# A change to a kernel

A Trainium2 kernel in Tile. Each change is traced through the code before it is run; then its result is given, and at the end why.

## The inputs

From the reference program:

~~~python
D_MODEL = 1024
BATCH = 1
SEQ = 512
DEPTH = 2
GRID_W = 64
CTX_LEN = 256
HEAD_DIM = 64
A_HEADS = 8
A_KV_HEADS = 2
A_WINDOW = 128
A_BLOCK = 128
B_HEADS = 8
NA_ROWS = 8
NA_COLS = 16
QA_W = A_HEADS * HEAD_DIM
KVA_W = A_KV_HEADS * HEAD_DIM
QKVB_W = B_HEADS * HEAD_DIM
EVEN_SPLITS = (QA_W, QA_W + KVA_W, QA_W + 2 * KVA_W, QA_W + 2 * KVA_W + QKVB_W, QA_W + 2 * KVA_W + 2 * QKVB_W)
EVEN_IN = QA_W + 2 * KVA_W + 3 * QKVB_W
EVEN_OUT = (A_HEADS + B_HEADS) * HEAD_DIM
C_HEADS = 16
C_Q_RANK = 384
C_KV_RANK = 256
C_NOPE = 64
C_ROPE = 32
C_V = 64
C_IN = C_Q_RANK + C_KV_RANK + C_ROPE
C_OUT = C_HEADS * C_V
Q_BLOCK = 128
D_FF = 4 * D_MODEL
N_EVEN = (DEPTH + 1) // 2
N_ODD = DEPTH // 2
ROPE_THETA = 10000.0
NORM_EPS = 1e-6
NEG_INF = -1e30
kernel_name = 'hybrid_prefix_dit_block'
~~~

The reference program's inputs, by name, type and shape:

~~~text
x: float32 [1, 512, 1024]
c: float32 [1, 1024]
ctx: float32 [1, 256, 1024]
c_ctx: float32 [1024]
ada_w: float32 [2, 1024, 6144]
ada_b: float32 [2, 6144]
norm_mix: float32 [2, 1024]
norm_mlp: float32 [2, 1024]
mlp_w1: float32 [2, 1024, 4096]
mlp_w2: float32 [2, 4096, 1024]
e_w_in: float32 [1, 1024, 2304]
e_w_out: float32 [1, 1024, 1024]
a_q_norm: float32 [1, 64]
a_k_norm: float32 [1, 64]
a_sink: float32 [1, 8]
b_q_norm: float32 [1, 64]
b_k_norm: float32 [1, 64]
b_rpb: float32 [1, 8, 15, 31]
o_w_in: float32 [1, 1024, 672]
o_qa_norm: float32 [1, 384]
o_kva_norm: float32 [1, 256]
o_w_uq: float32 [1, 384, 1536]
o_w_ukv: float32 [1, 256, 2048]
o_qn_nope: float32 [1, 64]
o_qn_rope: float32 [1, 32]
o_kn_nope: float32 [1, 64]
o_kn_rope: float32 [1, 32]
o_w_out: float32 [1, 1024, 1024]
~~~

## The kernel

This version passes the check below. Parts that the changes do not touch are left out, as marked.

~~~python
from collections import defaultdict
from contextlib import ExitStack
import numpy as np
import concourse.bass as bass
import concourse.tile as tile
from concourse import mybir
from concourse._compat import with_exitstack
F32 = mybir.dt.float32
F32R = mybir.dt.float32r
BF16 = mybir.dt.bfloat16
AF = mybir.ActivationFunctionType
ALU = mybir.AluOpType
AX = mybir.AxisListType
NL = 512
NCX = 256
NT = NL + NCX
EPS = 1e-6
RPB_PAD = 24
SEG = ((0, NL), (NL, NCX))
WCOLS = 1024
UNITS0_OF = {"kva": 0, "qa01": 1, "qa23": 2, "kqb0": 3, "kqb1": 4, "kqb2": 5, "kqb3": 6}
class Clock:
    LAG = {("pe", "act"): 0.2, ("pe", "dve"): 0.2, ("act", "pe"): 0.25, ("dve", "pe"): 0.25, ("pool", "pe"): 0.2,
           ("pool", "dve"): 0.08, ("dma", "pe"): 0.0, (None, "pe"): 0.0}
    def __init__(self):
        self.t = defaultdict(float)
        self._done = defaultdict(lambda: (0.0, None))
        self._used = defaultdict(lambda: (0.0, None))
# ... lines 29 to 39 left out
    def done(self, a, eng="pe"):
# ... lines 41 to 92 left out
class Engine:
    def __init__(self, eng, name, clock):
        self.eng, self.name, self.clock = eng, name, clock
# ... lines 96 to 102 left out
class Ring:
    def __init__(self, clock, pool, tags, shape, dtype=F32):
        self.clock, self.pool, self.shape, self.dtype = clock, pool, shape, dtype
        self.free = [(0.0, t) for t in tags]
        self.held = {}
    def ready(self):
        return min(self.free)[0] if self.free else None
    def need(self, n):
        return Need(self, n)
    def get(self, name, shape=None, dtype=None):
        slot = min(self.free)
        self.free.remove(slot)
        t = self.pool.tile(list(shape or self.shape), dtype or self.dtype, tag=slot[1], bufs=1, name=name)
        self.clock.set_done(t, slot[0], None)
        self.clock.set_used(t, slot[0], None)
        self.held[t.tensor.name] = slot[1]
        return t
    def put(self, t):
        n = t.tensor.name
        self.free.append((self.clock.used(t), self.held.pop(n)))
class Need:
    def __init__(self, ring, n):
        self.ring, self.n = ring, n
# ... lines 126 to 128 left out
class Slots:
    def __init__(self, tiles):
        self.free = list(tiles)
        self.gone = []
    def drop(self, t):
        self.gone.append(t)
        self.free = [f for f in self.free if f is not t]
    def ready(self):
        return 0.0 if self.free else None
    def get(self):
        return self.free.pop(0)
    def put(self, t):
        if not any(t is g for g in self.gone):
            self.free.append(t)
def weave(clock, streams):
    live = []
# ... lines 145 to 212 left out
):
    nc = tc.nc
    ctx.enter_context(tc.manual_schedule())
    ck = Clock()
# ... lines 217 to 223 left out
    wp = ctx.enter_context(tc.tile_pool(name="wp", bufs=1))
    sm = ctx.enter_context(tc.tile_pool(name="sm", bufs=4))
    pp = ctx.enter_context(tc.tile_pool(name="pp", bufs=1, space=bass.MemoryType.PSUM))
# ... lines 227 to 230 left out
    def banks(*ids):
        return Ring(ck, pp, [f"b{i}" for i in ids], [128, 512])
# ... lines 233 to 276 left out
    class Weights:
        def __init__(self, seq):
            self.seq, self.at = seq, 0
            self.raws = ring(wp, "raw", 3, [128, WCOLS])
            self.his = ring(wp, "wh", 3, [128, WCOLS], F32R)
            self.los = ring(wp, "wl", 3, [128, WCOLS], F32R)
            self.loaded, self.split = [], []
            self.spare = 0
# ... lines 285 to 292 left out
        def pump(self, force=False):
            while self.loaded and self.his.ready() is not None and (
                    force or ck.done(self.loaded[0][0]) <= ck.t["pe"]):
# ... lines 296 to 303 left out
        def take(self, name):
            if not self.split:
                self.load()
                self.pump(True)
            w = self.split.pop(0)
            assert w[2] == name, (w[2], name)
            self.pump()
            return w[0:2]
        def release(self, w):
            self.his.put(w[0])
            self.los.put(w[1])
            self.pump()
    def pick(n, psum):
        a = ck.t["act"] + 0.19 + n / 1200
        d = ck.t["dve"] + 0.07 + n / (960 if psum else 1920)
        return act if a < d else dve
    def copy(dst, src, psum=True):
        e = pick(src.free_size(), psum)
        if e is act:
# ... lines 323 to 325 left out
    def pick2(n):
        d = ck.t["dve"] + 0.07 + n / 960
        p = ck.t["pool"] + 0.3 + 2.3 * n / 1000
# ... lines 329 to 332 left out
    def hi_of(dst, src, g=None):
        e = pick(src.free_size(), True)
        if e is act:
            act.activation(dst, src, AF.Copy, scale=1.0 if g is None else g)
        elif g is None:
# ... lines 338 to 340 left out
    def lo_of(dst, src, hi, g=None):
        if g is None:
# ... lines 343 to 345 left out
    def tile8(wt):
        wh, wl = wt
        return lambda k: (wh[:, k * 128:(k + 1) * 128], wl[:, k * 128:(k + 1) * 128])
    def mm3(ps, w, a, first, last):
        wh, wl = w
        ah, al = a
        mm(ps, wh, ah, start=first, stop=False)
        mm(ps, wh, al, start=False, stop=False)
        mm(ps, wl, ah, start=False, stop=last)
    def cols(hl, t0, n):
        h, l = hl
        return lambda k: (h[:, k, t0:t0 + n], l[:, k, t0:t0 + n])
    def gemm(ps, w, a, kt=8):
        for k in range(kt):
            mm3(ps, w(k), a(k), k == 0, k == kt - 1)
    def mm3t(ps, a, w, first, last):
        wh, wl = w
        ah, al = a
        mm(ps, ah, wh, start=first, stop=False)
        mm(ps, ah, wl, start=False, stop=False)
        mm(ps, al, wh, start=False, stop=last)
    UNITS0 = ["kva", "qa01", "qa23"] + [x for i in range(4) for x in (f"kqb{i}", f"vb{i}")]
    seq = []
    for i, u in enumerate(UNITS0):
        if u[0] == "v":
            seq.append((e_w_v[int(u[2])], u))
        else:
            seq += [(e_w_in[UNITS0_OF[u], j], f"{u}_{j}") for j in range(2)]
    seq += [(e_w_out[m], f"eo{m}") for m in range(8)]
    def mlp_seq(layer):
        for c in range(4):
            for f in range(8):
                yield mlp_w1[layer, c * 8 + f], f"w1_{layer}_{c}_{f}"
# ... lines 379 to 388 stand in the diff
    sT = cp.tile([128, 8, 32], F32, name="sT")
    mod = [cp.tile([128, 48, 2], F32, name=f"mod{i}") for i in range(2)]
    def silu():
        dve.memset(sT, 0.0)
        e_c = sm.tile([128, 8, 2], F32, tag="ec", bufs=1, name="e_c")
        act.activation(e_c, cc_sb, AF.Exp, scale=-1.0)
        dve.tensor_scalar(e_c, e_c, 1.0, None, op0=ALU.add)
# ... lines 396 to 398 left out
    def ada_load(ring_, layer, j, e, k):
        raw = ring_.get(f"ada_raw{layer}{j}{e}{k}", [128, 4, 256])
        src = ada_w[layer, k * 128:(k + 1) * 128, j * 2048:(j + 1) * 2048]
# ... lines 402 to 407 left out
    def ada_finish(ps, mring, rows_, layer, j):
        row = rows_.get(f"ada_row{layer}{j}", [128, 512])
        copy(row, ps)
        yield [row, mring]
        pt = mring.get(f"ada_pt{layer}{j}", [128, 4, 128])
# ... lines 413 to 415 left out
        for cond in range(2):
            dve.tensor_tensor(
                mod[layer][:, 16 * j:16 * j + 16, cond].rearrange("p (g c) -> p g c", g=4),
                pt.rearrange("p c (g o) -> p o g c", g=4)[:, cond],
                adab_sb[:, layer, 16 * j:16 * j + 16].rearrange("p (g c) -> p g c", g=4),
                op=ALU.add,
            )
        mring.put(pt)
    def ada_stream(bank, mring, rows_, parts):
        steps = [(layer, j, e, k) for layer, j in parts for e in range(2) for k in range(8)]
        W.spare = 1
        yield [W.raws]
        nxt = ada_load(W.raws, *steps[0])
        ps = None
        for i, (layer, j, e, k) in enumerate(steps):
            raw = nxt
            yield [raw] + ([bank] if ps is None else [])
            if ps is None:
                ps = bank.get(f"ada_ps{layer}{j}")
            ada_mm(ps, e, k, raw)
            W.raws.put(raw)
            if i + 1 < len(steps):
                nxt = ada_load(W.raws, *steps[i + 1])
            if k == 7 and e == 1:
                yield [rows_]
                yield from ada_finish(ps, mring, rows_, layer, j)
                bank.put(ps)
                ps = None
        W.spare = 0
        W.load()
    def coefs(layer, which):
        a = cp.tile([128, 8, 2], F32, name=f"coef{layer}{which}")
        sc = mod[layer][:, 24 * which + 8:24 * which + 16, :]
        for cond in range(2):
            dve.scalar_tensor_tensor(
                a[:, :, cond], sc[:, :, cond], 1.0, norms_sb[:, which, layer, :],
                op0=ALU.add, op1=ALU.mult)
        return a, mod[layer][:, 24 * which:24 * which + 8, :]
    def gate(layer, which):
        return mod[layer][:, 24 * which + 16:24 * which + 24, :]
# ... lines 456 to 471 left out
    def run(g):
        for _ in g:
            pass
# ... lines 475 to 478 left out
    def spread(r, y, t0, n, p=(0, 128)):
        for t in range(n // 128):
            c = t0 // 128 + t
            mm(r[p[0]:p[1], t * 128:(t + 1) * 128], y[:, c:c + 1].to_broadcast([128, p[1] - p[0]]), ident,
               start=True, stop=True, skip_group_check=True)
    class Fold:
        def __init__(self, mring, xt, T, cf, tags, name):
            self.x, self.T, self.cf, self.name, self.mring = xt, T, cf, name, mring
            self.hh = area(tags[0]).tile([128, 8, T + 2], F32R, tag=tags[0], name=f"hh_{name}")
            self.hl = area(tags[1]).tile([128, 8, T + 2], F32R, tag=tags[1], name=f"hl_{name}")
            b = cf[1]
            copy(self.hh[:, :, NL:NL + 2], b, False)
            dve.tensor_tensor(self.hl[:, :, NL:NL + 2], b, self.hh[:, :, NL:NL + 2].bitcast(F32), op=ALU.subtract)
            self.parts = [(0, 0, NL, 0)] + ([(1, NL, NCX, NL + 2)] if T == NT else [])
        def put(self, k):
            a = self.cf[0]
            for si, t0, n, c0 in self.parts:
                act.activation(self.hh[:, k, c0:c0 + n], self.x[:, k, t0:t0 + n], AF.Copy, scale=a[:, k, si:si + 1])
                dve.scalar_tensor_tensor(self.hl[:, k, c0:c0 + n], self.x[:, k, t0:t0 + n], a[:, k, si:si + 1],
                                         self.hh[:, k, c0:c0 + n].bitcast(F32), op0=ALU.mult, op1=ALU.subtract)
            sq = sqs().get(f"nsq_{self.name}{k}")
            act.activation(sq[:, 0:self.T], self.x[:, k, 0:self.T], AF.Square)
            if k == 0:
                self.acc = sq
            elif k < 7:
                pool.tensor_tensor(self.acc[:, 0:self.T], self.acc[:, 0:self.T], sq[:, 0:self.T], op=ALU.add)
                sqs().put(sq)
            else:
                self.last = sq
        def stat(self):
            nb = self.T // 128
            st = self.mring.get(f"nst_{self.name}", [128, 16])
            for i, sq in enumerate((self.acc, self.last)):
                stats(st, sq, i, 2, nb)
                sqs().put(sq)
            box = []
            run(rsq([(st[:, 0:nb], 0, 1.0 / 1024)], nb, self.name, box))
            self.mring.put(st)
            self.r = qgs().get(f"fr_{self.name}")
            return box[0]
        def spread(self, y):
            for si, t0, n, _ in self.parts:
                r = self.mring.get(f"nr_{self.name}{si}")
                spread(r, y, t0, n)
                copy(self.r[:, t0:t0 + n], r[:, 0:n])
                self.mring.put(r)
        def free(self):
            qgs().put(self.r)
        def segs(self):
# ... lines 528 to 530 left out
        def evac(self, ps, seg, dst, box):
            _, _, parts, sh = seg
            if sh is not None:
                b = sm.tile([128, 2], F32, tag="bs", bufs=6, name=f"bs_{ps.tensor.name}")
                dve.tensor_copy(b, ps[:, sh:sh + 2])
                box.append(b)
            for si, t0, n, o in parts:
                dve.tensor_tensor(dst[:, t0:t0 + n], ps[:, o:o + n], self.r[:, t0:t0 + n], op=ALU.mult)
    class Half:
        def __init__(self, name, emit, locs, chunks, dst, ready, sdone=None, vdone=None, sink=None):
            self.name, self.emit, self.locs, self.chunks, self.dst, self.ready = name, emit, locs, chunks, dst, ready
            self.sdone, self.vdone, self.sink = sdone or (lambda: None), vdone or (lambda: None), sink
            self.vready = lambda: True
            self.scored = 0
            self.p = [None, None]
    class LazyV:
        def __init__(self, f):
            self.f = f
        def __getitem__(self, h):
            return self.f(h)
    def scores(halves, S, P, sums, h, turn):
        for i, hf in enumerate(halves):
# ... lines 553 to 586 left out
            S.put(c)
            for s, b, w, _ in loc:
                act.activation(p[:, b, 256:256 + w], s, AF.Exp, bias=nm[:, b:b + 1],
                               accum_out=hf.sums[:, 1, h, b:b + 1])
            for l in ls:
                S.put(l)
# ... lines 593 to 595 left out
            hf.two = bool(loc) or sink is not None
# ... lines 597 to 599 left out
    def values(halves, M, O, P, PT, RB, sums):
        for hf in halves:
# ... lines 602 to 605 left out
            def pv(ci):
                kn, v, b0, nb, _ = hf.chunks[ci]
# ... lines 608 to 611 left out
                PT.put(pts.pop(ci))
            for ci in range(nch):
                kn, v, b0, nb, cs = hf.chunks[ci]
                w = nb * 128
                yield [M, PT] + hf.p
# ... lines 617 to 621 left out
                pts[ci] = PT.get(f"pt_{hf.name}{ci}")
                copy(pts[ci][0:kn, 0:2 * w], pt[0:kn, 0:2 * w])
                M.put(pt)
                if ci == nch - 1:
                    for p in hf.p:
                        P.put(p)
                if ci:
                    yield [pts[ci - 1]] + ([O] if o is None else [])
                    if o is None:
                        o = O.get(f"o_{hf.name}")
# ... lines 632 to 646 left out
            yield [RB]
            rb = RB.get(f"rb_{hf.name}")
# ... lines 649 to 651 left out
            RB.put(rb)
            O.put(o)
            hf.vdone()
    def gemms(jobs, M):
        for job in jobs:
            yield [job.ready]
            yield from job.gemm(M)
            job.done = True
    def preps(jobs, M):
        for job in jobs:
            yield [lambda: job.done or job.early]
            yield from job.prep(M)
            job.prepped = True
    def finishes(jobs, M):
        for job in jobs:
            yield [lambda: job.prepped]
            yield from job.finish(M)
    class Job:
        def __init__(self, name, ready=None):
            self.name, self.ready = name, ready or (lambda: True)
            self.done, self.early, self.prepped = False, False, False
        def prep(self, M):
            yield from ()
    class Wide(Job):
# ... lines 676 to 681 stand in the diff
            w = tile8(wt)
            for i, seg in enumerate(self.segs):
                t0, n = seg[0], seg[1]
                a = cols(self.a, t0, n)
                yield [M, wt[0], wt[1], self.a[0], self.a[1]]
                ps = M.get(f"g_{self.name}{t0}")
                for k in range(8):
                    mm3(ps[:, 0:n], w(k), a(k), k == 0, k == 7)
                    if k < 7:
                        yield []
                if i == len(self.segs) - 1:
                    W.release(wt)
                self.evac(ps, seg)
                M.put(ps)
    GCUTS = [(0, 64), (64, 128), (192, 128), (320, 128), (448, 64), (512, 128), (640, 128)]
    def square(dst, src):
        n = src.free_size()
        if ck.t["act"] + 0.19 + n / 1200 < ck.t["pool"] + 0.3 + 2.3 * n / 1000:
# ... lines 700 to 712 left out
    def mixer0(hh, hl, ap, oT):
        S, O, M, A = banks(0, 1, 2), banks(3), banks(4, 5, 6), banks(7)
        P = ring(ap, "P", 3, [128, 2, 648])
        PT = ring(ap, "PT", 3, [128, 512])
        RB = ring(ap, "rb", 1, [128, 256])
        SU = ring(ap, "su", 3, [128, 2, 2, 2])
        QK = ring(ap, "s", 10, [128, NT], F32R)
        RAW = ring(ap, "ur", 5, [128, 2, 256])
        SQ = ring(ap, "usq", 2, [128, 512])
        VT = ring(ap, "vt", 1, [128, NT])
# ... lines 723 to 736 left out
        jobs, halves, named, finished = [], [], {}, []
        ha = lambda k, b: (hh[:, k, b * 128:(b + 1) * 128], hl[:, k, b * 128:(b + 1) * 128])
        class Unit(Job):
            def __init__(self, name, tiles):
                super().__init__(name)
                self.early = True
                self.tiles = tiles
                self.normed = [t for t in tiles if t[0] != "v"]
                self.cw = 128 * len(self.normed)
                self.r, self.out = [], {}
            def weights(self, wt):
                return lambda k: tuple(x[:, (k % 4) * 256:(k % 4 + 1) * 256] for x in wt[k // 4])
            def gemm(self, M):
                wt = [W.take(f"{self.name}_{j}") for j in range(2)]
                w = self.weights(wt)
                for b in range(3):
                    yield [M, RAW, wt[0][1], wt[1][1]]
                    ps = M.get(f"g_{self.name}{b}", [128, 2, 256])
                    for i in range(2):
                        for k in range(8):
                            mm3t(ps[:, i, :], ha(k, 2 * b + i), w(k), k == 0, k == 7)
                            if b == 2 and i == 1 and k == 3:
                                W.release(wt[0])
                            if k % 2 and not (i == 1 and k == 7):
                                yield []
                    if b == 2:
                        W.release(wt[1])
                    self.evac(b, [ps[:, i, :] for i in range(2)], ps)
                    M.put(ps)
            def evac(self, b, parts, whole=None):
                r = RAW.get(f"ur_{self.name}{b}", [128, 2, self.cw])
                if self.cw == 256 and whole is not None:
                    copy(r, whole)
                elif whole is not None:
                    copy(r, whole[:, :, 0:128])
                    copy(va[:, 2 * b:2 * b + 2, :], whole[:, :, 128:256])
                else:
                    for i, p in enumerate(parts):
                        copy(r[:, i, :], p[:, 0:128])
                        copy(va[:, 2 * b + i, :], p[:, 128:256])
                self.r.append(r)
# ... lines 778 to 838 left out
            def turn(self, x, sn, t, u):
# ... lines 840 to 861 left out
        class V(Wide):
            def __init__(self, i, box):
                super().__init__(f"vb{i}", (hh, hl), SEG)
                self.box = box
            def begin(self):
                yield [VT]
                self.vt = VT.get(f"vt_{self.name}")
            def evac(self, ps, seg):
                t0, n = seg
                if t0 == 0:
                    copy(self.vt[:, 0:NL].rearrange("p (g r j) -> p r g j", g=8, r=8),
                         ps.rearrange("p (r g j) -> p r g j", r=8, g=8))
                else:
                    copy(self.vt[:, t0:t0 + n], ps[:, 0:n])
# ... lines 876 to 896 left out
        def qk(ps, h, q, qc, kd, kl, k0, n, last=True):
# ... lines 898 to 903 left out
        def window_pair(i):
            g = i // 2
            key = ("qa01", "qa23")[i // 2], i % 2
# ... lines 907 to 947 left out
        def na_pair(i):
# ... lines 949 to 951 left out
            class KQ(Unit):
                def gemm(self, M):
                    yield [TO]
                    t = TO.get(f"toep{i}")
                    for r in range(8):
                        o0 = 2 * i * 480 + (7 - r) * 32
                        pool.dma_start(t[r * 16:r * 16 + 16, :], rpb[:, o0:o0 + 736])
                    box["toep"] = t
                    yield from super().gemm(M)
                def prep(self, M):
                    if i == 0:
                        BT.free.append((ck.used(tab), "z1"))
# ... lines 964 to 972 left out
                    yield from super().prep(M)
            jobs.append(KQ(kn_, [("k", 3, None, g_kb, 8), ("q", 2, None, g_qb, 4)]))
            jobs.append(V(i, box))
            kk = lambda h: (named[kn_, 0][h], named[kn_, 0][2])
            q = lambda: named[kn_, 1]
            def cemit(blocks):
                def emit(h, c):
                    for b, n in enumerate(blocks):
                        qk(c[:, b, :], h, q(), n * 128, *kk(h), NL, NCX)
# ... lines 982 to 996 left out
            for f in range(2):
                ns = (2 * f, 2 * f + 1)
                chunks = list(ctxc)
                for c, (c0, kn) in enumerate(((0, 64), (64, 128), (192, 128), (320, 128), (448, 64))):
# ... lines 1001 to 1003 left out
                def dst(o, r, f=f):
                    d = oT[:, 4 + i, 0:NL].rearrange("p (r c j) -> p c r j", r=8, c=4)
# ... lines 1006 to 1010 left out
                halves.append(Half(f"b{i}{f}", cemit(ns), [local(f)], chunks, dst, ready, sdone))
                halves[-1].vready = lambda: vn_ in named
            def dstc(o, r):
                dve.tensor_tensor(oT[:, 4 + i, NL:NT], o, r, op=ALU.mult)
# ... lines 1015 to 1021 left out
            halves.append(Half(f"bc{i}", cemit((4, 5)), [], ctxc, dstc, ready, sdonec, vdonec))
            halves[-1].vready = lambda: vn_ in named
# ... lines 1024 to 1027 left out
        wt = [W.take(f"kva_{j}") for j in range(2)]
        w = kva.weights(wt)
        six = banks(0, 1, 2, 3, 4, 5)
        ps = [six.get(f"g_kva{b}", [128, 256]) for b in range(6)]
        for k in range(8):
            for b in range(6):
                mm3t(ps[b], ha(k, b), w(k), k == 0, k == 7)
        for b in range(3):
            kva.evac(b, [ps[2 * b], ps[2 * b + 1]])
        for x in wt:
            W.release(x)
        kva.done = True
        turn = [0]
        weave(ck, [values(halves, M, O, P, PT, RB, SU), scores(halves, S, P, SU, 0, turn), scores(halves, S, P, SU, 1, turn), finishes(jobs, M), preps(jobs, M),
                   ada_stream(A, M, PT, [(0, 1), (0, 2)]), gemms(jobs[1:], M)])
    def mixer1(fold):
        S, O, M = banks(0, 1, 2, 4), banks(3), banks(5, 6, 7)
        lr = big.tile([128, 2, 3072], F32R, tag="A", name="lr")
        kb = big.tile([128, 8, NT], F32R, tag="B", name="kb")
        zt = late.tile([128, 4096], F32, tag="oT1", name="zt")
        zq = zt[:, 0:1536].rearrange("p (k t) -> p k t", k=3)
        zkv = zt[:, 1536:3072].rearrange("p (k t) -> p k t", k=2)
        rope = zt[:, 3072:4096].rearrange("p (a t) -> p a t", a=2)
        act.dma_start(rope[64:96], rope96_in)
        tab = late.tile([128, 640], F32, tag="rope", name="ropeq")
        act.dma_start(tab, ropeq_in)
        qcos, qsin = tab[:, 0:128].rearrange("p (b d) -> p b d", b=4), tab[:, 128:].rearrange("p (x d) -> p x d", d=32)
        cq = tuple(lr[:, s, 0:1536].rearrange("p (k t) -> p k t", k=3) for s in range(2))
        ckv = tuple(lr[:, s, 1536:3072].rearrange("p (k t) -> p k t", k=2) for s in range(2))
        named, jobs, fins, halves, lateP = {}, [], [], [], {}
        sq_, qg_ = sqs(), qgs()
        R = slice(64, 96)
        a3 = (fold.hh, fold.hl)
        class Low(Wide):
            def __init__(self, name, k, nk, z, dst, gcol, rank, segs, sh):
                super().__init__(name, a3, segs)
                self.k, self.nk, self.z, self.dst, self.gcol, self.rank, self.sh = k, nk, z, dst, gcol, rank, sh
            def begin(self):
                yield [qg_]
                self.t, self.b = qg_.get(f"lt_{self.name}"), []
            def evac(self, ps, seg):
                fold.evac(ps, seg, self.t, self.b)
                z = self.z[:, self.k]
                for si, t0, n, o in seg[2]:
                    act.activation(z[:, t0:t0 + n], self.t[:, t0:t0 + n], AF.Identity, bias=self.b[0][:, si:si + 1])
            def finish(self, M):
                T = self.dst[0].shape[2]
# ... lines 1075 to 1094 left out
                for t0, n in SEG[:1 + (T == NT)]:
                    yield [box[0], M]
                    r = M.get(f"lr_{self.name}{t0}")
                    spread(r, box[0], t0, n)
# ... lines 1099 to 1105 left out
        class Rot(Wide):
            def __init__(self):
                super().__init__("oi5", a3, fold.segs())
            def begin(self):
                yield [qg_]
                self.t, self.b = qg_.get("kr_t"), []
            def evac(self, ps, seg):
                fold.evac(ps, seg, self.t, self.b)
                for si, t0, n, o in seg[2]:
                    act.activation(self.t[R, t0:t0 + n], self.t[R, t0:t0 + n], AF.Identity,
                                   bias=self.b[0][R, si:si + 1])
            def gemm(self, M):
                yield from super().gemm(M)
                fold.free()
                mlapool()
            def finish(self, M):
# ... lines 1122 to 1132 left out
                yield from rsq([(st[:, 0:6], 0, 1.0 / 32)], 6, "kr", box)
                M.put(st)
                yield [M, lambda: len(sq_.free) == 2, sq_]
                pr = M.get("pr_kr")
                mm(pr[R, :], perm9[R, :], kg[R, 0:NL], start=True, stop=True)
                t1, t2 = sq_.get("t1_kr"), sq_.get("t2_kr")
                dve.tensor_tensor(t1[R, 0:NL], pr[R, :], rope[R, 1, :], op=ALU.mult)
                M.put(pr)
                dve.scalar_tensor_tensor(t2[R, 0:NL], kg[R, 0:NL], g_kr[R], rope[R, 0, :], op0=ALU.mult, op1=ALU.mult)
                dve.tensor_tensor(t2[R, 0:NL], t2[R, 0:NL], t1[R, 0:NL], op=ALU.add)
                for t0, n in SEG:
                    yield [M, box[0]]
                    r = M.get(f"r_kr{t0}")
                    spread(r, box[0], t0, n, (64, 96))
                    if t0 == 0:
                        dve.tensor_tensor(t1[R, t0:t0 + n], t2[R, 0:NL], r[R, 0:n], op=ALU.mult)
# ... lines 1149 to 1154 left out
                for j in (0, 4):
                    act.activation(kb[R, j + 1:j + 4, :], kb[R, j:j + 1, :].bitcast(F32).to_broadcast([32, 3, NT]),
                                   AF.Copy)
                sq_.put(t1)
                sq_.put(t2)
                named["kr"] = True
        for k in range(2):
            jobs.append(Low(f"oi{3 + k}", k, 2, zkv, ckv, 10, 256, fold.segs(), {} if k == 0 else jobs[0].sh))
# ... lines 1163 to 1178 stand in the diff
        def out_tile():
            if "o" not in lateP:
                lateP["o"] = late.tile([128, 8, NL], F32, tag="oT1", name="oT1")
            return lateP["o"]
        class SlotView:
            def __init__(self, key):
                self.key = key
            @property
            def free(self):
                return lateP[self.key].free if lateP else []
            def ready(self):
                return lateP[self.key].ready() if lateP else None
            def get(self, name=None, shape=None):
# ... lines 1192 to 1211 stand in the diff
                elif self.i == 6:
                    VS.drop(lent[0])
                yield [qg_, VS]
                self.raw = qg_.get(f"kr_{self.name}", [128, 6, 128])
                self.box["v"] = VS.get()
                wt = W.take(self.name)
                for b in range(3):
                    yield [M, wt[0], wt[1], ckv[0], ckv[1]]
                    ps = M.get(f"g_{self.name}{b}", [128, 2, 256])
                    for i in range(2):
                        for k in range(2):
                            mm3t(ps[:, i, :], tok(ckv, k, 2 * b + i),
                                 tuple(x[:, k * 256:(k + 1) * 256] for x in wt), k == 0, k == 1)
                        if i == 0:
                            yield []
                    if b == 2 and self.i % 2:
                        W.release(wt)
# ... lines 1229 to 1231 left out
                wts["kv"] = wt
# ... lines 1233 to 1246 left out
            def finish(self, M):
                raw = self.raw
                yield [lambda: len(KS.free) >= 2, raw]
                kts = [KS.get(), KS.get()]
                for t0, n, bs in ((0, NL, range(4)), (NL, NCX, range(4, 6))):
# ... lines 1252 to 1254 left out
                        pe.transpose(ps[:, b * 128 - t0:b * 128 - t0 + 128], raw[:, b, :], ident)
                    for h in range(2):
                        p = slice(64 * h, 64 * h + 64)
                        hi_of(kts[h][0][0:64, t0:t0 + n], ps[p, 0:n], g_kn[p])
                        lo_of(kts[h][1][0:64, t0:t0 + n], ps[p, 0:n], kts[h][0][0:64, t0:t0 + n], g_kn[p])
                    M.put(ps)
                qg_.put(raw)
# ... lines 1262 to 1268 stand in the diff
                w2, w01 = wts["kv"], W.take(self.name)
                ws = [tuple(x[:, k * 384:(k + 1) * 384] for x in w01) for k in range(2)]
                ws.append(tuple(x[:, 512:896] for x in w2))
                for b in range(4):
                    yield [M, w01[0], w01[1], cq[0], cq[1]] + ([qg_] if b % 2 == 0 else [])
                    if b % 2 == 0:
                        self.raw.append(qg_.get(f"qr_{self.name}{b}", [128, 2, 384]))
                    ps = M.get(f"g_{self.name}{b}", [128, 384])
# ... lines 1277 to 1280 left out
                    if b == 3:
                        W.release(w2)
                        W.release(w01)
                    copy(self.raw[b // 2][:, b % 2, :], ps)
                    M.put(ps)
            def prep(self, M):
                hd = lambda r: r.rearrange("p b (h d) -> p (b h) d", d=96)
                ss = sm.tile([128, 32], F32, tag="ssq", bufs=2, name=f"ss_{self.name}")
                for b, raw in enumerate(self.raw):
# ... lines 1290 to 1300 left out
                for b, raw in enumerate(self.raw):
# ... lines 1302 to 1312 left out
            def out(self, p, M):
                qs = []
                for h in range(2):
                    yield [Q, M] + self.raw
                    q = Q.get()
# ... lines 1318 to 1328 left out
                        qg_.put(r)
        class Second(Job):
            def __init__(self, uq):
                super().__init__(uq.name + "b")
                self.uq, self.done, self.prepped = uq, True, True
            def finish(self, M):
                yield from self.uq.out(1, M)
# ... lines 1336 to 1343 stand in the diff
                kh, kl = box["k"][h]
                qh, ql = box["q"][h]
                for j, (a, b) in enumerate(((qh, kh), (qh, kl), (ql, kh))):
                    mm(ps, a[:, n * 128:n * 128 + 128], b[:, k0:k0 + w], start=j == 0, stop=j == 2,
                       skip_group_check=True)
            def cemit(f):
                def emit(h, c):
                    for b in range(2):
                        qk(h, c[:, b, :], 2 * f + b, NL, NCX)
                return emit
            def local(n):
                def emit(h, s):
                    qk(h, s, n, 0, NL)
                    return [(s, n % 2, NL, None)]
                return emit
            ready = lambda: "k" in box and "q" in box and "kr" in named
            vs = lambda c: LazyV(lambda h: box["v"][:, c // 2, c % 2, 64 * h:64 * h + 64])
            for f in range(2):
# ... lines 1362 to 1365 left out
                def sdone(f=f):
                    if f == 1:
                        for q in box["q"]:
                            Q.put(q)
                        for k in box["k"]:
                            KS.put(k)
                def vdone(f=f):
                    if f == 1:
                        VS.put(box["v"])
                halves.append(Half(f"c{i}{f}", cemit(f), [local(2 * f), local(2 * f + 1)], chunks, dst, ready, sdone,
                                   vdone))
# ... lines 1377 to 1383 stand in the diff
                                 op0=ALU.mult, op1=ALU.add)
    def out_proj(M, o, xt, g, segs, name, fold, order):
        for m in range(8):
            wt = W.take(f"{name}{m}")
            w = tile8(wt)
            pss = []
            for si, (t0, n) in enumerate(segs):
                ps = M.get(f"ps_{name}{m}{si}")
                a = cols(o, t0, n)
                for i, k in enumerate(order):
                    mm3(ps[:, 0:n], w(k), a(k), i == 0, i == 7)
                pss.append(ps)
            W.release(wt)
            for si, (t0, n) in enumerate(segs):
                add_res(xt, m, pss[si], g, t0, n, si)
                M.put(pss[si])
            fold.put(m)
    def mlp(M, layer, fold, xt, g, tags, side, nxt):
        T = fold.T
        segs = SEG[:1 + (T == NT)]
# ... lines 1404 to 1411 stand in the diff
            uh = area(tags[0]).tile([128, 8, T], F32R, tag=tags[0], name=f"uh{layer}{c}")
            ul = area(tags[1]).tile([128, 8, T], F32R, tag=tags[1], name=f"ul{layer}{c}")
            for f in range(8):
                first = c == 0 and f == 0
                name = f"{layer}_{c}_{f}"
                wt = W.take(f"w1_{name}")
                w = tile8(wt)
                box = []
                pss = []
                for seg in fold.segs():
                    ps = M.get(f"p1_{name}{seg[0]}")
                    a = cols((fold.hh, fold.hl), seg[0], seg[1])
                    for k in range(7 if first else 8):
                        mm3(ps[:, 0:seg[1]], w(k), a(k), k == 0, k == 7)
                    pss.append((ps, seg, a))
                if first:
                    y = fold.stat()
                    for ps, seg, a in pss:
                        mm3(ps[:, 0:seg[1]], w(7), a(7), False, True)
                    fold.spread(y)
                W.release(wt)
                r = qgs().get(f"r_{name}")
                for ps, seg, _ in pss:
                    fold.evac(ps, seg, r, box)
                    M.put(ps)
                    for si, t0, n, o in seg[2]:
                        act.activation(r[:, t0:t0 + n], r[:, t0:t0 + n], AF.Relu, bias=box[0][:, si:si + 1])
# ... lines 1439 to 1441 left out
                split(uh[:, f, 0:T], ul[:, f, 0:T], u[:, 0:T])
                sqs().put(u)
                along()
            if c == 3:
                fold.free()
            for m in range(8):
                wt = W.take(f"w2_{layer}_{c}_{m}")
                w = tile8(wt)
# ... lines 1450 to 1460 stand in the diff
                    M.put(pss[si])
                if c == 3:
                    if nxt is None:
                        sp.dma_start(out[m * 128:(m + 1) * 128, :], xt[:, m, 0:NL])
                    else:
                        nf.put(m)
                along()
        return nf
    hh = big.tile([128, 8, NT], F32R, tag="A", name="hh_a0")
    hl = big.tile([128, 8, NT], F32R, tag="B", name="hl_a0")
    allb = banks(0, 1, 2, 3, 4, 5, 6)
    with tc.tile_pool(name="az", bufs=1) as az:
        azr = Ring(ck, az, [f"az{i}" for i in range(16)], [128, 1024])
        azq = Ring(ck, az, [f"aq{i}" for i in range(3)], [128, NT])
        raws = [[ada_load(azr, 0, 0, e, k) for k in range(8)] for e in range(2)]
        W.load()
# ... lines 1477 to 1492 left out
        for t0, n in SEG:
            r = allb.get(f"nr_a0{t0}")
            spread(r, box[0], t0, n)
            rs.append(r)
        for k in range(8):
            for r, (t0, n) in zip(rs, SEG):
# ... lines 1499 to 1508 left out
        for k in range(8):
            for si, (t0, n) in enumerate(SEG):
                dve.tensor_scalar(x_sb[:, k, t0:t0 + n], x_sb[:, k, t0:t0 + n], a[:, k, si:si + 1], b[:, k, si:si + 1],
# ... lines 1512 to 1515 left out
    oT = big.tile([128, 8, NT], F32, tag="x", name="oT")
    ORDER = list(range(8))
    with tc.tile_pool(name="at0", bufs=1) as ap0:
        mixer0(hh, hl, ap0, oT)
    late = ctx.enter_context(tc.tile_pool(name="late", bufs=1))
    oh = big.tile([128, 8, NT], F32R, tag="A", name="oh0")
    ol = big.tile([128, 8, NT], F32R, tag="B", name="ol0")
    for k in ORDER:
        split(oh[:, k, :], ol[:, k, :], oT[:, k, :])
    x1 = big.tile([128, 8, NT], F32, tag="x", name="x1")
    for k in range(0, 8, 2):
        sp.dma_start(x1[:, k:k + 2, 0:NL], xv[:, k:k + 2])
        sp.dma_start(x1[:, k:k + 2, NL:NT], cv[:, k:k + 2])
    M = banks(0, 1, 2, 3, 4, 5, 6)
    fold = Fold(M, x1, NT, coefs(0, 1), ("C", "D"), "m0")
    out_proj(M, (oh, ol), x1, gate(0, 0), SEG, "eo", fold, ORDER)
# ... lines 1532 to 1539 stand in the diff
    for k in range(8):
        split(oh1[:, k, :], ol1[:, k, :], oT1[:, k, :])
    M = banks(0, 1, 2, 3, 4, 5, 6, 7)
    fold = Fold(M, x1, NL, coefs(1, 1), ("B", "D"), "m1")
    out_proj(M, (oh1, ol1), x1, gate(1, 0), SEG[:1], "oo", fold, list(range(8)))
    mlp(M, 1, fold, x1, gate(1, 1), ("A", "oT1"), None, None)
def _constants():
    f = np.float32
# ... lines 1548 to 1551 left out
    t = np.arange(NL)
    row, col = t // 64, t % 64
    def table(dim):
        half = dim // 4
        inv = (f(10000.0) ** (-np.arange(half, dtype=f) / f(half))).astype(f)
        c, s = np.zeros((dim, NL), f), np.zeros((dim, NL), f)
        for p, pos in enumerate((row, col)):
# ... lines 1559 to 1590 left out
def _layout(i):
# ... lines 1592 to 1609 left out
    kr = i["o_kn_rope"][0]
    cols = [two(i["a_q_norm"][0]), two(i["a_k_norm"][0]), two(i["b_q_norm"][0]), two(i["b_k_norm"][0]),
            two(i["o_kn_nope"][0]), pad(np.concatenate([i["o_qn_nope"][0], i["o_qn_rope"][0]])),
            np.concatenate([kr, kr, kr, kr])]
    cols += list(i["o_qa_norm"][0].reshape(3, 128)) + list(i["o_kva_norm"][0].reshape(2, 128))
    d["gains"] = np.stack(cols, 1)
# ... lines 1616 to 1619 left out
    w = i["o_w_in"][0]
    d["o_w_in"] = _tiles(np.concatenate([w[:, 0:640], w[:, 576:672], w[:, 576:608]], 1))
    ukv = i["o_w_ukv"][0].reshape(256, 16, 2, 64)
    kv = np.concatenate([_tiles(ukv[:, :, s].reshape(256, 1024)) for s in range(2)], 3).reshape(8, 128, 512)
    uq = _tiles(i["o_w_uq"][0], 384).reshape(4, 128, 1152)
    d["o_w_qkv"] = np.concatenate([kv[0::2], uq[:, :, 768:], uq[:, :, 0:768], kv[1::2]], 2)
# ... lines 1626 to 1646 left out
~~~

## The check

Each version is built for the chip and then run in the instruction-level simulator with its race detector on. The run must end, and the outputs must be finite and agree with the reference within bounds. A version can fail by a data race, a semaphore race, a deadlock, NaN or inf, wrong values, a read of memory that it has not written, or a refusal by the build. The simulator fills memory that was never written with NaN and refuses most reads of bytes that still belong to an earlier tile. Tile gives a tile its slot at its first write; tiles of one tag take their slots in the order in which the code first writes them, while other ready work may be reordered; a deadlock over slots is found when the kernel is built. The race detector takes semaphore waits and drains, with what follows from them, as order. Queue order serves between TensorE's matmuls and transposes, except in the row-tile case below; on another engine it does not order a compute instruction's write after an earlier compute instruction's read, whatever the distance. It also counts as data races, when nothing orders them, two engines on one PSUM bank and 32-partition quadrant, reads included; two matmuls from different row tiles of one tiling mode into one bank and quadrant; and two Pool instructions in which different Q7 cores both read or both write the same 16 partitions, the cores being counted from each operand's start partition. A wait on an engine's compute instruction covers its earlier compute instructions. Most reads of SBUF or PSUM bytes last written under another tensor's name are refused, padding included.

## Change 1, to the kernel above

~~~diff
--- before.py
+++ after.py
@@ -379,10 +379,10 @@
             for m in range(8):
                 yield mlp_w2[layer, c, m], f"w2_{layer}_{c}_{m}"
     seq += list(mlp_seq(0))
-    seq += [(o_w_in[t], f"oi{t}") for t in (3, 4, 0, 1, 2, 5)]
+    seq += [(o_w_in[t], f"oi{t}") for t in (3, 4, 0, 1, 2)]
     for i in range(4):
-        seq += [(o_w_qkv[i, :, 0:896], f"kv{2 * i}"), (o_w_qkv[i, :, 896:1664], f"uq{i}"),
-                (o_w_qkv[i, :, 1664:2176], f"kv{2 * i + 1}")]
+        seq += [(o_w_qkv[i, :, 0:896], f"kv{2 * i}")] + ([(o_w_in[5], "oi5")] if i == 0 else [])
+        seq += [(o_w_qkv[i, :, 896:1664], f"uq{i}"), (o_w_qkv[i, :, 1664:2176], f"kv{2 * i + 1}")]
     seq += [(o_w_out[m], f"oo{m}") for m in range(8)]
     seq += list(mlp_seq(1))
     W = Weights(seq)
@@ -676,6 +676,27 @@
         def __init__(self, name, a, segs, ready=None):
             super().__init__(name, ready)
             self.a, self.segs = a, segs
+        def first(self, M, fold):
+            for _ in self.begin():
+                pass
+            wt = W.take(self.name)
+            w = tile8(wt)
+            pss = []
+            for seg in self.segs:
+                ps = M.get(f"g_{self.name}{seg[0]}")
+                a = cols(self.a, seg[0], seg[1])
+                for k in range(7):
+                    mm3(ps[:, 0:seg[1]], w(k), a(k), k == 0, False)
+                pss.append((ps, seg, a))
+            y = fold.stat()
+            for ps, seg, a in pss:
+                mm3(ps[:, 0:seg[1]], w(7), a(7), False, True)
+            W.release(wt)
+            fold.spread(y)
+            for ps, seg, a in pss:
+                self.evac(ps, seg)
+                M.put(ps)
+            self.done = True
         def gemm(self, M):
             yield from self.begin()
             wt = W.take(self.name)
@@ -1163,16 +1184,14 @@
         lat_segs = [(256, 258, [(0, 256, 256, 0)], 256), (0, 256, [(0, 0, 256, 0)], None)]
         for k in range(3):
             jobs.append(Low(f"oi{k}", k, 3, zq, cq, 7, 384, lat_segs, {} if k == 0 else jobs[2].sh))
-        jobs.append(Rot())
         fins += jobs
+        VS = Slots([late.tile([128, 3, 2, 128], F32, tag="V", name="V0")] +
+                   [fold.x[:, 3 * j:3 * j + 3, NL:NT].rearrange("p k (c m) -> p k c m", c=2) for j in range(2)])
         KS = Slots([(kb[0:96, j], kb[0:96, 4 + j]) for j in range(4)])
         def mlapool():
             pc = late.tile([128, 6 * NT + 1536], F32, tag="C", name="P1")
             pd = late.tile([128, 4096], F32R, tag="D", name="D1")
             lateP["P"] = Slots([pc[:, j * 2 * NT:(j + 1) * 2 * NT].rearrange("p (b t) -> p b t", b=2) for j in range(3)])
-            vs_ = [late.tile([128, 3, 2, 128], F32, tag=f"V{j}", name=f"V{j}") for j in range(1)]
-            vs_ += [fold.x[:, 3 * j:3 * j + 3, NL:NT].rearrange("p k (c m) -> p k c m", c=2) for j in range(2)]
-            lateP["V"] = Slots(vs_)
             lateP["Q"] = Slots([(pd[0:96, j * 1024:j * 1024 + 512], pd[0:96, j * 1024 + 512:(j + 1) * 1024])
                                 for j in range(4)])
             lateP["PT"] = Slots([pc[:, 6 * NT + j * 512:6 * NT + (j + 1) * 512] for j in range(3)])
@@ -1192,20 +1211,19 @@
                 return lateP[self.key].get()
             def put(self, t):
                 lateP[self.key].put(t)
-            def drop(self, t):
-                lateP[self.key].drop(t)
         lent = []
-        P, PT, Q, VS = (SlotView(k) for k in ("P", "PT", "Q", "V"))
+        P, PT, Q = (SlotView(k) for k in ("P", "PT", "Q"))
         RB = ring(late, "rb", 1, [128, 256])
         SU = ring(late, "su", 3, [128, 2, 2, 2])
         wts = {}
         tok = lambda a, k, b: (a[0][:, k, b * 128:(b + 1) * 128], a[1][:, k, b * 128:(b + 1) * 128])
         class KV(Job):
             def __init__(self, i, box):
-                super().__init__(f"kv{i}", lambda: "oi4" in named and bool(lateP))
+                super().__init__(f"kv{i}", lambda: "oi4" in named)
                 self.i, self.box = i, box
             def gemm(self, M):
                 if self.i == 2:
+                    yield [lambda: "kr" in named]
                     lent.append(out_tile().rearrange("p k t -> p (k t)")[:, 6 * NL:6 * NL + NT].rearrange(
                         "p (k c m) -> p k c m", k=3, c=2))
                     VS.put(lent[0])
@@ -1262,7 +1280,7 @@
                 self.box["k"] = kts
         class UQ(Job):
             def __init__(self, i, boxes):
-                super().__init__(f"uq{i}", lambda: "oi2" in named and bool(lateP))
+                super().__init__(f"uq{i}", lambda: "oi2" in named)
                 self.i, self.boxes = i, boxes
                 self.raw = []
             def gemm(self, M):
@@ -1336,8 +1354,10 @@
         boxes = [{} for _ in range(8)]
         for i in range(0, 8, 2):
             trio = [KV(i, boxes[i]), UQ(i // 2, boxes[i:i + 2]), KV(i + 1, boxes[i + 1])]
+            if i == 0:
+                trio.insert(1, Rot())
             jobs += trio
-            fins += trio + [Second(trio[1])]
+            fins += trio + [Second(trio[-2])]
         def pair(i):
             box = boxes[i]
             def qk(h, ps, n, k0, w):
@@ -1377,7 +1397,9 @@
         for i in range(8):
             pair(i)
         turn = [0]
-        weave(ck, [values(halves, M, O, P, PT, RB, SU), scores(halves, S, P, SU, 0, turn), scores(halves, S, P, SU, 1, turn), finishes(fins, M), preps(jobs, M), gemms(jobs, M)])
+        jobs[0].first(M, fold)
+        weave(ck, [values(halves, M, O, P, PT, RB, SU), scores(halves, S, P, SU, 0, turn),
+                   scores(halves, S, P, SU, 1, turn), finishes(fins, M), preps(jobs, M), gemms(jobs[1:], M)])
         return lateP["o"]
     def add_res(xt, m, ps, g, t0, n, si):
         dve.scalar_tensor_tensor(xt[:, m, t0:t0 + n], ps[:, 0:n], g[:, m, si:si + 1], xt[:, m, t0:t0 + n],
@@ -1404,8 +1426,8 @@
         step = [0]
         def along():
             step[0] += 1
-            while side is not None and step[0] >= 1.2:
-                step[0] -= 1.2
+            while side is not None and step[0] >= 0.9:
+                step[0] -= 0.9
                 next(side, None)
         nf = None
         for c in range(4):
@@ -1450,11 +1472,12 @@
                 if c == 3 and m == 0 and nxt is not None:
                     run(side)
                     nf = nxt()
-                pss = []
-                for si, (t0, n) in enumerate(segs):
-                    ps = M.get(f"p2_{layer}{c}{m}{si}")
-                    gemm(ps[:, 0:n], w, cols((uh, ul), t0, n))
-                    pss.append(ps)
+                pss = [M.get(f"p2_{layer}{c}{m}{si}") for si in range(len(segs))]
+                u2 = [cols((uh, ul), t0, n) for t0, n in segs]
+                for ks in (range(7), (7,)):
+                    for ps, u, (t0, n) in zip(pss, u2, segs):
+                        for k in ks:
+                            mm3(ps[:, 0:n], w(k), u(k), k == 0, k == 7)
                 W.release(wt)
                 for si, (t0, n) in enumerate(segs):
                     add_res(xt, m, pss[si], g, t0, n, si)
@@ -1532,8 +1555,6 @@
     side = ada_stream(banks(7), M, qgs(), [(1, 0), (1, 1), (1, 2)])
     fold = mlp(M, 0, fold, x1, gate(0, 1), ("A", "B"), side,
                lambda: Fold(M, x1, NT, coefs(1, 0), ("C", "D"), "a1"))
-    y = fold.stat()
-    fold.spread(y)
     oT1 = mixer1(fold)
     oh1 = big.tile([128, 8, NL], F32R, tag="A", name="oh1")
     ol1 = late.tile([128, 8, NL], F32R, tag="C", name="ol1")
~~~

### Trace

1. The hunks in order.
   - `seq`: weight `oi5` moves from after `oi2` to between `kv0` and `uq0`.
   - `Wide.first`: an eager GEMM that takes PSUM from `M` and calls `fold.stat()` and `fold.spread(y)` in the middle.
   - `Rot()` leaves the early jobs. `VS` is built up front with tag "V" plus two views of `fold.x`, and leaves `lateP`.
   - `SlotView.drop` goes. `VS` is no longer a view. `KV` is ready without `lateP`. `KV(2)` waits for "kr" before `out_tile()`.
   - `UQ` is ready without `lateP`.
   - `Rot` goes into the first trio; `Second(trio[-2])`.
   - `jobs[0].first(M, fold)` runs before the weave, and `gemms` takes `jobs[1:]`.
   - `along`: 1.2 becomes 0.9.
   - w2 GEMM: k 0..6 for both segments, then k 7.
   - The `fold.stat()` and `fold.spread(y)` before `mixer1` are removed.

2. Weight order. Takes are oi3 (`first`), oi4, oi0, oi1, oi2, kv0, oi5, uq0, kv1, kv2, uq1, kv3 and so on. `seq` now gives exactly that, so `assert w[2] == name` holds. There are three slots in `his`. kv0 stays held until UQ0 (`if b == 2 and self.i % 2: W.release(wt)`), oi5 is the second, and uq0 fits as the third. This closes.

3. Trio and finishes. For i = 0, trio is [KV0, Rot, UQ0, KV1], and `trio[-2]` is UQ0; for length 3 it is the middle entry, again UQ. `fins += jobs` copies the five Lows before the trios are added. `first` sets `self.done = True`, so `preps(jobs, M)` passes job 0 and sets `prepped`. This closes.

4. V slots. Does KV0 write memory still in use? V0 is a fresh tile. The other two are views of x1 columns 512..767 under x1's own name. The context columns are last read by `fold.put`, emitted in the MLP before `mixer1`. Later `out_proj` and `Fold` "m1" use `SEG[:1]` and T = NL, so they touch columns below 512 only. `Slots` has `ready`, `get`, `put` and `drop`. This closes.

5. Tag "oT1". `zt` holds zq, zkv and rope, and `out_tile()` makes the next tile of that tag. KV(2) follows UQ0, which needs "oi2" in `named`, so zq and zkv have been consumed. The rope rows are read in `Rot.finish`, which ends with `named["kr"] = True`, and the new wait covers it. `lateP` is filled by `mlapool()` at the end of Rot's GEMM, before UQ0 and KV(2). This closes.

6. kb rows. KV0's finish writes rows 0:64 and Rot writes rows 64:96. The scores wait for "k", "q" and "kr". This closes.

7. w2 GEMM. Each bank has its own group: start at k = 0, stop at k = 7, two banks open in separate tiles. The Trainium skill (PSUM) says `first_mm` clears bits only in its own bank and quadrants, so neither group disturbs the other. This closes.

8. PSUM banks in `first`. `M` there is `banks(5, 6, 7)`, a new `Ring` whose free list is (0.0,b5), (0.0,b6), (0.0,b7). `fold.segs()` covers 770 columns (512 + 2 + 256), more than one bank's 512, so at least two segments. The two `M.get` calls give b5 and b6. Both stay live through `fold.stat()` and `fold.spread(y)`, because evac and `M.put(ps)` come after.
   `fold.stat` takes `self.mring.get(...)`. That ring is the one given in `Fold(M, x1, NT, coefs(1, 0), ("C", "D"), "a1")`, the outer `M = banks(0, 1, 2, 3, 4, 5, 6)`. It knows nothing of the new ring's holdings, and both rings use tags b5 and b6 with `bufs=1`. Question: can it hand out b5 or b6 here?

9. The outer ring by hand, taking `min(self.free)` as oldest-used first (the clock's details are left out, so this is the likely order).
   - Start 0 1 2 3 4 5 6. `out_proj` "eo" makes 16 gets in pairs: queue 2 3 4 5 6 0 1.
   - First MLP unit: ps on 2 and 3; st = 4, r = 5, r = 6; then 2 and 3 return: queue 0 1 4 5 6 2 3.
   - 63 further pairs follow, 126 gets, a multiple of 7, plus three `ada_pt` gets.
   - If each `ada_pt` is returned at once, the rotation is 129 mod 7 = 3: queue 5 6 2 3 0 1 4. `st` gets b5.

10. The other case: lines 413 to 415 may hold a yield, so that `ada_pt` stays out until the next `next(side)`. With 0.9, n calls of `along` make floor(n / 0.9) steps. The pt gets are steps 20, 39 and 58, and the returns are 21, 40 and 59. That is along 18 to 19, both in 36, and 53 to 54.
    - Units 2..18: queue 3 0 1 4 5 6 2. pt = 3 across unit 19: 4 5 6 2 0 1 3.
    - Units 20..36: 3 4 5 6 2 0 1; pt = 3 returned: 4 5 6 2 0 1 3.
    - Units 37..53: 3 4 5 6 2 0 1; pt = 3 across unit 54: 6 2 0 1 4 5 3.
    - Units 55..64, 20 gets: 3 6 2 0 1 4 5.
    Then st = b3 and the first spread tile is b6. Either reading lands on a bank that `first` still holds.

11. What follows from such an overlap. The spread tile on b6 gets its slot at its first write, `spread(r, y, t0, n)`, only once `g_oi3`'s tile on b6 is released. That tile's last reader is `self.evac(ps, seg)`, whose `fold.evac` multiplies by `self.r`, which is filled from the spread tiles. The spread waits for the evac and the evac waits for the spread. With `st` on b5 the cycle is the same through `y`. In the old code stat and spread ended before any tile of the new ring was written; in `mlp` both tiles come from one ring.

12. The rest. `along` at 0.9 ends the side stream by along 54, before `run(side)` at c = 3, m = 0, where an exhausted generator is harmless. After each `W.raws.put(raw)` the next `ada_load` finds a slot. For `qgs`, `begin` takes one tile before `fold.stat` takes another, with the earlier ones already returned; the ring's size is left out.

13. Weighing. Weights, V slots, "oT1", kb and the GEMM order close. The two rings over b5 and b6 do not: three gets from the outer ring must all miss two banks, and both hand counts hit one. The remaining doubt is the clock's exact ordering in left-out lines. The forecast is a slot cycle found when the kernel is built.

Verdict before the run: it deadlocks (chance of passing: 27 in 100).

### Result

The version deadlocked.

~~~text
DeadlockException: Deadlock detected!
Tile raw_oi5_9737 (needed by I-9738, InstDMACopy from kernel.py::99) is waiting for a slot of tag 'raw1' of pool 'wp' (bufs=1); all of that tag's slots are held by raw_oi1_9510.
Tile nst_a1_9702 (needed by I-9703, InstMatmult from kernel.py::99) is waiting for a slot of tag 'b5' of pool 'pp' (bufs=1); all of that tag's slots are held by g_oi3512_9658.
If the tiles on a line above must be live at the same time, raise bufs= for their tag or give some of them another tag.
  line 1664, in kernel: with tile.TileContext(nc) as tc:
~~~

## Trying a fix

Steps 8 and 11 found it: `nst_a1_9702`, for I-9703, wants `b5`, held by `g_oi3512_9658`. The `raw1` line, where `raw_oi5_9737` waits behind `raw_oi1_9510`, likely follows. Stat and spread must draw on the ring `first` draws on; its third bank suffices.

~~~diff
--- before.py
+++ after.py
@@ -1064,4 +1064,5 @@
     def mixer1(fold):
         S, O, M = banks(0, 1, 2, 4), banks(3), banks(5, 6, 7)
+        fold.mring = M
         lr = big.tile([128, 2, 3072], F32R, tag="A", name="lr")
         kb = big.tile([128, 8, NT], F32R, tag="B", name="kb")
~~~

With two segments held on b5 and b6, `nst_a1` and then each `nr_a1` tile take b7 in turn, each put back before the next get. None needs an evac of `oi3`, so the cycle opens and the weights behind it move. The bank count is exactly three. The remaining risk is a second fault in the moved `Rot`, such as the left-out size of the `qgs` ring; that weighs less than the clear cure. Chance of passing: 85 in 100.

The patched version passed the check.

The run confirms that drawing stat and spread from the ring of `first` opens the cycle, and that no second fault was hidden behind it. The `raw1` line went with it, as the try expected, and the worry about the `qgs` ring did not come true. The try took the count of two segments, which leaves b7 free, without seeing the left-out body of `fold.segs`; the build would have found no third bank to hand out had there been three. The patch cures the fault for the check; the patched version was not run on a chip. All of the change stays; given up is overlap between the two spread tiles, which now share b7. No other printed place needs mending.

## Why change 1 failed

The deciding rule is that a tag with `bufs=1` serves one live tile, whichever `Ring` hands it out; each ring's free list knows only its own gets and puts. It comes from the code and from the message. The starting kernel ran `y = fold.stat()` and `fold.spread(y)` before `mixer1`, so those tiles were finished before the new ring wrote any.

On a chip. The build stops while the instructions are being ordered, so no program exists and nothing reaches a chip.

The trace in hindsight. Steps 8, 9 and 11 decided it and hold: two rings over the same tags, `st` on b5, and the cycle between evacuation and spread. Step 9 recounts: 126 + 3 = 129 gets, 129 mod 7 = 3, so the queue starts at 5. Step 10 rested on the left-out lines after the `ada_pt` get; its conditional `st = b3` did not occur. Step 12 left the size of `qgs` open, and the patched version passed with it. The message settles the doubt of step 13 about the clock's order, since `st` did ask for b5.

To carry over. When a helper that allocates through a stored ring is moved inside a region holding tiles of another ring, check whether the two rings name the same single-slot tags, since neither free list knows what the other holds. A shared tag alone only makes the later tile wait; it deadlocks when a remaining use of the held tile depends on what the helper produces or, under `manual_schedule`, is written behind the helper's waiting instruction on the same engine.
